# Macaron block: two gated FFNs around an SGU and S5 mixer

A Trainium2 kernel in Tile, and a series of changes to it. Each change is traced through the code, then its result is given.

Weights stream through `raw` tiles of 2048 columns by `nc.sync` DMA, and ScalarE and VectorE split each into a rounded part `hi` and a remainder `lo`, three buffers of each. `job` runs matmuls over k into a two-bank `acc` tile, and its evacuation goes on `pend`; every 512 weight columns `take` calls `tick`, which keeps the splits `LOOK` chunks ahead and spends `credit` on background generators. `at` registers hooks for later ticks, among them `turned`, which transposes a result on TensorE through the two-slot PSUM tag `ms`. The generators `s5_prepare`, `layer_norm`, `sgu` and `s5_mix` interleave their work with the jobs at their yields; `s5_prepare`, `sgu` and `s5_mix` also use `ms`. Dependencies between accesses of a tile are tracked automatically, and `tc.manual_schedule()` keeps the written order.

## The inputs

The reference program's inputs, by name, type and shape:

~~~text
x: float32 [1, 256, 2048]
ffn1_norm: float32 [1, 2048]
ffn1_w_gate: float32 [1, 2048, 5632]
ffn1_w_up: float32 [1, 2048, 5632]
ffn1_w_down: float32 [1, 5632, 2048]
mix_norm: float32 [1, 2048]
w_in: float32 [1, 2048, 3072]
s5_a_re: float32 [1, 64, 64]
s5_a_im: float32 [1, 64, 64]
s5_log_dt: float32 [1, 64]
s5_b_re: float32 [1, 64, 64, 16]
s5_b_im: float32 [1, 64, 64, 16]
s5_c_re: float32 [1, 64, 16, 64]
s5_c_im: float32 [1, 64, 16, 64]
s5_d: float32 [1, 64, 16]
s5_w_glu: float32 [1, 1024, 1024]
s5_b_glu: float32 [1, 1024]
sgu_ln_g: float32 [1, 1024]
sgu_ln_b: float32 [1, 1024]
sgu_w_s: float32 [1, 8, 128, 128]
sgu_b_s: float32 [1, 8, 128]
w_branch_a: float32 [1, 1024, 2048]
w_branch_b: float32 [1, 1024, 2048]
w_gate: float32 [1, 2048, 4096]
b_gate: float32 [1, 4096]
w_out: float32 [1, 2048, 2048]
ffn2_norm: float32 [1, 2048]
ffn2_w_gate: float32 [1, 2048, 5632]
ffn2_w_up: float32 [1, 2048, 5632]
ffn2_w_down: float32 [1, 5632, 2048]
final_norm: float32 [2048]
~~~

## The kernel

This version passes the check below. Parts that the changes do not touch are left out, as marked.

~~~python
import math
from contextlib import ExitStack
import concourse.bass as bass
import concourse.tile as tile
from concourse import mybir
from concourse._compat import with_exitstack
from concourse.masks import make_identity
F32 = mybir.dt.float32
F32R = mybir.dt.float32r
BF16 = mybir.dt.bfloat16
AF = mybir.ActivationFunctionType
ALU = mybir.AluOpType
AX = mybir.AxisListType
PSUM = bass.MemoryType.PSUM
DRAM = bass.MemoryType.DRAM
P = 128
D = 2048
T = 256
DFF = 5632
KD = D // P
KF = DFF // P
EPS = 1e-6
N = 512
SUB = 2048
LOOK = 2
NRAW = 3
NSPL = 3
GROUPS = (4, 4, 3)
MAGIC = 12582912.0
# ... lines 30 to 34 left out
PI_IN = 3.1415925
NPAIR = 32
GP = 8
NG = NPAIR // GP
HALF = (slice(0, 64), slice(64, 128))
WARM = 10
def f(ap):
    return ap.bitcast(F32)
# ... lines 43 to 73 left out
):
    nc = tc.nc
    act, dve, pe, pool = nc.scalar, nc.vector, nc.tensor, nc.gpsimd
    cst = ctx.enter_context(tc.tile_pool(name="cst", bufs=1))
    ev = ctx.enter_context(tc.tile_pool(name="ev", bufs=1))
    wp = ctx.enter_context(tc.tile_pool(name="wp", bufs=1))
    hp = ctx.enter_context(tc.tile_pool(name="hp", bufs=1))
    dr = ctx.enter_context(tc.tile_pool(name="dr", bufs=1, space=DRAM))
    ps = ctx.enter_context(tc.tile_pool(name="ps", bufs=3, space=PSUM))
    ms = ctx.enter_context(tc.tile_pool(name="ms", bufs=2, space=PSUM))
    ctx.enter_context(tc.manual_schedule())
    x_sb = cst.tile([P, 2, D], F32, name="x_sb")
    vec_sb = cst.tile([P, 56], F32, name="vec_sb")
    dsk_sb = cst.tile([P, NPAIR], F32, name="dsk_sb")
    ident = cst.tile([P, P], F32, name="ident")
    eps_t = cst.tile([P, 1], F32, name="eps_t")
    ssq = cst.tile([P, 2, 4], F32, name="ssq")
    rho4 = cst.tile([P, NPAIR], F32, name="rho4")
# ... lines 92 to 94 left out
    def add(w, a=0, n=None):
        chunks.extend(w[i] for i in range(a, w.shape[0] if n is None else a + n))
# ... lines 97 to 120 left out
    NSUB = len(chunks)
    raws, splits = {}, {}
    st = dict(load=0, split=0, sub=0, off=0, tick=0)
    def load_to(i):
        while st["load"] <= min(i, NSUB - 1):
            j = st["load"]
            t = wp.tile([P, SUB], F32, tag="raw", name="raw", bufs=NRAW)
            nc.sync.dma_start(out=t, in_=chunks[j])
            raws[j] = t
            st["load"] += 1
    def split_piece(hi, lo, r, s):
        act.activation(out=hi[:, s], in_=r[:, s], func=AF.Copy)
        dve.tensor_tensor(out=lo[:, s], in0=r[:, s], in1=f(hi[:, s]), op=ALU.subtract)
    def split_to(i, parts=1):
        while st["split"] <= min(i, NSUB - 1):
            j = st["split"]
            load_to(j + NRAW - 1)
            r = raws.pop(j)
            hi = wp.tile([P, SUB], F32R, tag="whi", name="whi", bufs=NSPL)
            lo = wp.tile([P, SUB], F32R, tag="wlo", name="wlo", bufs=NSPL)
            w = SUB // parts
            for p in range(parts):
                split_piece(hi, lo, r, slice(p * w, p * w + w))
            splits[j] = (hi, lo)
            st["split"] += 1
# ... lines 146 to 148 left out
    credit = [0.0, 0.5]
    def at(delta, fn):
        hooks.setdefault(st["tick"] + delta, []).append(fn)
    def flush():
        while pend:
            pend.pop(0)()
    def tick():
# ... lines 156 to 159 left out
        if st["off"] == 0:
            split_to(st["sub"] + LOOK)
            splits.pop(st["sub"] - 1, None)
        credit[0] += credit[1]
# ... lines 164 to 172 left out
    def take(n):
        if st["off"] % N == 0:
            tick()
        hi, lo = splits[st["sub"]]
        a = st["off"]
        st["off"] += n
        if st["off"] == SUB:
            st["off"] = 0
            st["sub"] += 1
        return hi[:, a:a + n], lo[:, a:a + n]
    def drain():
        while fillers:
            for _ in fillers.pop(0):
                pass
    def new_acc():
        return ps.tile([P, 2, N], F32, tag="acc", name="acc")
    def step(acc, lhs, k, first, last):
        hi, lo = take(N)
        for h in range(2):
            t = slice(h * P, h * P + P)
            pe.matmul(acc[:, h, :], lhsT=lhs[:, k, 0, t], rhs=hi, start=first, stop=False)
            pe.matmul(acc[:, h, :], lhsT=lhs[:, k, 0, t], rhs=lo, start=False, stop=False)
            pe.matmul(acc[:, h, :], lhsT=lhs[:, k, 1, t], rhs=hi, start=False, stop=last)
    def job(lhs, kt, evac):
        acc = new_acc()
        for k in range(kt):
            step(acc, lhs, k, k == 0, k == kt - 1)
        pend.append(lambda: evac(acc))
    def ws_pair(rhs, kt, evac):
        acc = new_acc()
        for u in range(2):
            a = acc[:, u, :T]
            for k in range(kt):
                hi, lo = take(P)
                pe.matmul(a, lhsT=hi, rhs=rhs[:, k, 0, :], start=k == 0, stop=False)
                pe.matmul(a, lhsT=hi, rhs=rhs[:, k, 1, :], start=False, stop=False)
                pe.matmul(a, lhsT=lo, rhs=rhs[:, k, 0, :], start=False, stop=k == kt - 1)
        pend.append(lambda: evac(acc))
    def tmp():
        return ev.tile([P, 2, N], F32, tag="t", name="t", bufs=2)
    def small():
        return ev.tile([P, 8], F32, tag="sm", name="sm", bufs=2)
    def split2(dst, src, c=slice(0, T)):
        act.activation(out=dst[:, :, 0, c], in_=src, func=AF.Copy)
        dve.tensor_tensor(out=dst[:, :, 1, c], in0=src, in1=f(dst[:, :, 0, c]), op=ALU.subtract)
    def split_gain(dst, src, g, k):
        act.activation(out=dst[:, 0, :], in_=src, func=AF.Copy, scale=g[:, k:k + 1])
        dve.scalar_tensor_tensor(out=dst[:, 1, :], in0=src, scalar=g[:, k:k + 1],
                                 in1=f(dst[:, 0, :]), op0=ALU.mult, op1=ALU.subtract)
    def turned(src, c0, put):
        for b in range(2):
            q = ms.tile([P, 2, T], F32, tag="ms", name="q")
            for i in range(2):
                for h in range(2):
                    c = c0 + (2 * b + i) * P
                    pe.transpose(q[:, i, h * P:h * P + P], src[:, h, c:c + P], ident)
            put(b, q)
    def turned_dma(src, pl, put, wait):
        tt = tmp()
        for h in range(2):
            dve.transpose(out=tt[:, h, :], in_=src[:, h, :])
        d = dr.tile([P, 2, N], F32, tag="turn", name="turn", bufs=2)
        pool.dma_start(out=d, in_=tt)
        dv = d.rearrange("(a j) h (k b i) -> a b j (h k) i", a=4, b=4, k=4)
        w = pl.tile([P, 2, 4, P], F32, tag="tw", name="w")
        for a in range(4):
            pool.dma_start(out=w.rearrange("p h k (a i) -> p a (h k) i", a=4)[:, a], in_=dv[a])
        def arrived():
            for h in range(2):
                put(slice(h * P, h * P + P), w[:, h])
        at(wait, arrived)
    def rsqrt(dst, q, n, scratch):
        act.activation(out=dst, in_=q, func=AF.Sqrt, scale=1.0 / n, bias=eps_t)
        dve.reciprocal(dst, dst)
        dve.scalar_tensor_tensor(out=scratch, in0=q, scalar=EPS * n, in1=dst,
                                 op0=ALU.add, op1=ALU.mult)
        dve.scalar_tensor_tensor(out=scratch, in0=scratch, scalar=-0.5 / n, in1=dst,
                                 op0=ALU.mult, op1=ALU.mult)
        dve.scalar_tensor_tensor(out=dst, in0=scratch, scalar=1.5, in1=dst,
                                 op0=ALU.add, op1=ALU.mult)
    def square(m, h):
        j = ev.tile([P, N], BF16, tag="junk", name="junk", bufs=1)
        act.activation(out=j, in_=x_sb[:, h, m * N:m * N + N], func=AF.Square,
                       accum_out=ssq[:, h, m:m + 1])
    def rms(hs=slice(0, 2)):
        r = ev.tile([P, 2], F32, tag="rc", name="rc", bufs=2)[:, hs]
        s = small()
        n = hs.stop - hs.start
        dve.tensor_reduce(out=s[:, 0:n], in_=ssq[:, hs, :], axis=AX.X, op=ALU.add)
        rsqrt(r, s[:, 0:n], D, s[:, 2:2 + n])
        return r
    norm = {}
    def new_norm():
        norm["r"] = rms()
    def rc(h):
        return norm["r"][:, h:h + 1]
    def add_residual(acc, m, scale):
        xs = x_sb[:, :, m * N:m * N + N]
        dve.scalar_tensor_tensor(out=xs, in0=acc, scalar=scale, in1=xs, op0=ALU.mult, op1=ALU.add)
    def residual(hT, g, scale):
        def make(m):
            def put(b, q):
                for i in range(2):
                    k = 4 * m + 2 * b + i
                    split_gain(hT[:, k], q[:, i, :], g, k)
            def evac(acc):
                add_residual(acc, m, scale)
                for h in range(2):
                    square(m, h)
                at(2, lambda: turned(x_sb, m * N, put))
                if m == 3:
                    at(4, new_norm)
            return evac
        return make
    def ffn(hT, gp, last_down, begin=None, rates=None):
        state = {}
        def gate_evac(acc):
            s = tmp()
            for h in range(2):
                act.activation(out=s[:, h, :], in_=acc[:, h, :], func=AF.Silu, scale=rc(h))
            state["g"] = s
        def up_evac(gt, j, n):
            def put(b, q):
                split2(gt[:, 4 * j + 2 * b:4 * j + 2 * b + 2], q)
            def evac(acc):
                s = state["g"]
                for h in range(2):
                    dve.scalar_tensor_tensor(out=s[:, h, :], in0=acc[:, h, :], scalar=rc(h), in1=s[:, h, :],
                                             op0=ALU.mult, op1=ALU.mult)
                if j < n - 1:
                    turned_dma(s, gp, lambda c, w: split2(gt[:, 4 * j:4 * j + 4], w, c), 26)
                else:
                    at(2, lambda: turned(s, 0, put))
            return evac
        def down(m):
            return lambda acc: add_residual(acc, m, 0.5)
        for i, n in enumerate(GROUPS):
            gt = gp.tile([P, 16, 2, T], F32R, tag="gt", name="gt")
            if rates:
                credit[1] = rates[i]
            for j in range(n):
                if begin is not None and i == 0 and j == 0:
                    begin(gate_evac, up_evac(gt, j, n))
                    continue
                job(hT, KD, gate_evac)
                job(hT, KD, up_evac(gt, j, n))
            if i == len(GROUPS) - 1:
                last_down(gt, 4 * n)
            else:
                for m in range(4):
                    job(gt, 4 * n, down(m))
    stash_e = dr.tile([2, 2, 4, NPAIR, 64], F32, name="stash_e")
    stash_v = dr.tile([NG, P, 2 * GP * 64], F32, name="stash_v")
    stash_c = dr.tile([NG, P, 2 * GP * 80], F32, name="stash_c")
    stash_g = dr.tile([NG, 16, 2 * GP * 64], F32, name="stash_g")
    stash_t = dr.tile([NG, P, GP * 64], F32, name="stash_t")
    stash_w = dr.tile([NG, P, 2 * GP * 64], F32, name="stash_w")
    u_dr = dr.tile([P, 4, 8, 64], F32, name="u_dr")
    y_dr = dr.tile([P, 4, 8, 64], F32, name="y_dr")
    def s5_prepare():
        pa = tc.alloc_tile_pool(name="pa", bufs=1)
        en = pa.tile([P, 2, 1, NPAIR], F32, name="en")
        an = pa.tile([P, 2, 5, NPAIR], F32, name="an")
        wn = pa.tile([P, 2, 6, NPAIR], F32, name="wn")
        em = pa.tile([64, 2, 4, 64], F32, name="em")
        am = pa.tile([64, 2, 4, 64], F32, name="am")
        pq = tc.alloc_tile_pool(name="pq", bufs=1)
        lc = pq.tile([P, 3, NPAIR], F32, name="lc")
        lm = pq.tile([64, 3, 64], F32, name="lm")
        pool.dma_start(out=lc, in_=s5l)
        pool.dma_start(out=lm, in_=s5m)
        pc = pq.tile([P, 14, NPAIR], F32, name="pc")
        pm = pq.tile([64, 14, 64], F32, name="pm")
        wc = pq.tile([P, NPAIR], F32R, name="wc")
        wm = pq.tile([64, 64], F32R, name="wm")
        L = [dict(r=pc, l=lc, e=en, a=an, w=wc), dict(r=pm, l=lm, e=em, a=am, w=wm)]
        def tt_(o, a, b, op):
            dve.tensor_tensor(out=o, in0=a, in1=b, op=op)
        def arg(x, v):
            return x if isinstance(x, (int, float)) else x(v)
        def R(i):
            return lambda v: v["r"][:, i, :]
        def Lm(i):
            return lambda v: v["l"][:, i, :]
        def A(i, d):
            return lambda v: v["a"][:, i, d, :]
        def E(i, d):
            return lambda v: v["e"][:, i, d, :]
        def tt2(o, a, b, op, vs=L):
            for v in vs:
                tt_(o(v), a(v), b(v), op)
        def ts2(o, a, s1, s2, op0, op1):
            for v in L:
                if s2 is None:
                    dve.tensor_scalar(out=o(v), in0=a(v), scalar1=s1, scalar2=None, op0=op0)
                else:
                    dve.tensor_scalar(out=o(v), in0=a(v), scalar1=s1, scalar2=s2, op0=op0, op1=op1)
        def stt2(o, a, s1, b, op0, op1):
            for v in L:
                dve.scalar_tensor_tensor(out=o(v), in0=a(v), scalar=s1, in1=b(v), op0=op0, op1=op1)
        def act2(o, a, fn, scale=1.0):
            for v in L:
                act.activation(out=o(v), in_=a(v), func=fn, scale=scale)
        def cmul2(o, a, b, vs=L):
            s = [R(9), R(10), R(11), R(12)]
            tt2(s[0], a[0], b[0], ALU.mult, vs)
            tt2(s[1], a[1], b[1], ALU.mult, vs)
            tt2(s[2], a[0], b[1], ALU.mult, vs)
            tt2(s[3], a[1], b[0], ALU.mult, vs)
            tt2(o[0], s[0], s[1], ALU.subtract, vs)
            tt2(o[1], s[2], s[3], ALU.add, vs)
        def exp2(dst, x, r, n):
            W = lambda v: v["w"]
# ... lines 386 to 460 left out
        pb = tc.alloc_tile_pool(name="pb", bufs=1)
        def scratch(n, *dims):
            t = pb.tile([P, GP * 80], F32, tag=f"m{n}", name=f"m{n}")
            w = 1
            for d_ in dims:
                w *= d_
            names = " ".join("abcd"[:len(dims)])
            return t[:, :w].rearrange(f"p ({names}) -> p {names}", **dict(zip("abcd", dims)))
        def product(o_re, o_im, sh, w, b, conj):
# ... lines 470 to 472 left out
            yield
            tt_(o_re, m[0], m[1], ALU.subtract)
            m = [scratch(i, *sh[1:]) for i in range(2)]
            tt_(m[0], w(0), b(1), ALU.mult)
            yield
            tt_(m[1], w(1), b(0), ALU.mult)
            if conj:
                dve.scalar_tensor_tensor(out=o_im, in0=m[0], scalar=-1.0, in1=m[1],
                                         op0=ALU.mult, op1=ALU.subtract)
            else:
                tt_(o_im, m[0], m[1], ALU.add)
            yield
        se = stash_e.rearrange("i l s q p -> i (l s) (q p)")
        def load_par(g):
            t = pb.tile([P, 4, GP, 16], F32, tag="par", name="par", bufs=2)
            pool.dma_start(out=t, in_=s5bc[:, :, g * GP:(g + 1) * GP, :])
            return t
        for g in range(NG):
            gw = slice(g * GP * 64, (g + 1) * GP * 64)
            eb = pb.tile([P, 2, GP * 64], F32, tag="p0", name="eb")
            for i in range(2):
                pool.dma_start(out=eb[:, i, :], in_=se[i, :, gw].unsqueeze(1).to_broadcast([8, 16, GP * 64]))
            bt = pb.tile([P, 2, GP * 64], F32, tag="p1", name="bt")
            pool.dma_start(out=bt, in_=s5bt[:, :, gw])
# ... lines 497 to 501 left out
            vt = pb.tile([P, 2, GP * 64], F32, tag="p2", name="vt")
# ... lines 503 to 508 left out
        for g in range(NG):
            gs = slice(g * GP, (g + 1) * GP)
            par = parn
            if g + 1 < NG:
                parn = load_par(g + 1)
            sh = [P, GP, 5, 16]
            ca = pb.tile([P, 2, GP, 5, 16], F32, tag="ca", name="ca")
            yield from product(ca[:, 0], ca[:, 1], sh,
                               lambda i: an[:, i, :, gs].rearrange("p s q -> p q s").unsqueeze(3).to_broadcast(sh),
                               lambda i: par[:, 2 + i].unsqueeze(2).to_broadcast(sh), True)
            pool.dma_start(out=stash_c[g], in_=ca.rearrange("p i q s c -> p (i q s c)"))
            sb = [P, GP, 16]
            bb = pb.tile([P, 2, GP, 16], F32, tag="bb", name="bb")
            yield from product(bb[:, 0], bb[:, 1], sb, lambda i: en[:, i, 0, gs].unsqueeze(2).to_broadcast(sb),
                               lambda i: par[:, i], False)
            cas = pb.tile([P, GP, 2, 64], F32, tag="p1", name="cas")
            bbs = pb.tile([P, GP, 2, 16], F32, tag="bbs", name="bbs")
            for i in range(2):
                for h in range(2):
                    q = slice(64 * h, 64 * h + 64)
                    o = slice(64 * i, 64 * i + 64)
                    act.activation(out=cas[o, :, h, :], in_=ca[q, i, :, 0:4, :].rearrange("p q s c -> p q (s c)"),
                                   func=AF.Copy)
                    act.activation(out=bbs[o, :, h, :], in_=bb[q, i], func=AF.Copy)
                yield
            gsb = pb.tile([16, 2 * GP, 64], F32, tag="p2", name="gsb")
            for b in range(2):
                q = ms.tile([P, 512], F32, tag="ms", name="q")
                for j in range(4):
                    for h in range(2):
                        o = (2 * j + h) * 64
                        pe.matmul(q[0:16, o:o + 64], lhsT=bbs[:, 4 * b + j, h, :], rhs=cas[:, 4 * b + j, h, :],
                                  start=True, stop=True)
                yield
                act.activation(out=gsb[:, 8 * b:8 * b + 8, :].rearrange("p q x -> p (q x)"), in_=q[0:16, :],
                               func=AF.Copy)
            pool.dma_start(out=stash_g[g], in_=gsb.rearrange("p q x -> p (q x)"))
            tt = pb.tile([P, GP, 64], F32, tag="tt", name="tt")
            pool.memset(tt, 0.0)
            gv = stash_g[g].rearrange("c (q l x) -> c q l x", l=2, x=64)
            for l in range(2):
                for s in range(4):
                    o = 64 * l + 16 * s
                    pool.dma_start(out=tt[o:o + 16, :, 16 * s:64], in_=gv[:, :, l, 0:64 - 16 * s])
            pool.dma_start(out=stash_t[g], in_=tt.rearrange("p q x -> p (q x)"))
            yield
        for g in range(NG):
            gs = slice(g * GP, (g + 1) * GP)
            tab = pb.tile([P, 2, GP, 64], F32, tag="p0", name="tab")
            dve.memset(tab[:, 0, :, 0:1], 1.0)
            dve.memset(tab[:, 1, :, 0:1], 0.0)
            for l in range(6):
                n = 1 << l
                sh = [P, 2, GP, n]
                m0 = scratch(0, 2, GP, n)
                m1 = scratch(1, 2, GP, n)
                w = lambda i: wn[:, i, l, gs].unsqueeze(1).unsqueeze(3).to_broadcast(sh)
                tt_(m0, tab[:, :, :, 0:n], w(0), ALU.mult)
                tt_(m1, tab[:, :, :, 0:n], w(1), ALU.mult)
                if l > 3:
                    yield
                tt_(tab[:, 0, :, n:2 * n], m0[:, 0], m1[:, 1], ALU.subtract)
                tt_(tab[:, 1, :, n:2 * n], m0[:, 1], m1[:, 0], ALU.add)
                if l > 1:
                    yield
            pool.dma_start(out=stash_w[g], in_=tab.rearrange("p i q j -> p (i q j)"))
            yield
        pb.release()
        pa.release()
    def s5_mix(sp, u_all):
        def load_v(g):
            t = sp.tile([P, 2, GP, 64], F32, tag="vt", name="vt")
            pool.dma_start(out=t.rearrange("p i q x -> p (i q x)"), in_=stash_v[g])
            return t
        uv = u_dr.rearrange("(q l c) s k j -> q l s c (k j)", q=4, l=2)
        yv = y_dr.rearrange("(q l c) s k j -> q l s c (k j)", q=4, l=2)
        def load_u(g):
            t = sp.tile([P, GP, 64], F32, tag="u4", name="u4", bufs=2)
            for l in range(2):
                pool.dma_start(out=t[64 * l:64 * l + 64].rearrange("p q j -> p (q j)"), in_=uv[g, l])
            return t
# ... lines 590 to 592 left out
        yT = boxes["yT"] = mxb.tile([P, 4, 8, 64], F32, tag="uy", name="yT")
        xs = sp.tile([P, 2, GP, 65], F32, name="xs")
        dve.memset(xs, 0.0)
        def o_(o, a, b, op):
            dve.tensor_tensor(out=o, in0=a, in1=b, op=op)
        fl = lambda t: t.rearrange("p q j -> p (q j)")
        def load_tab(g):
            t = sp.tile([P, 2, GP, 64], F32, tag="tab", name="tab")
            pool.dma_start(out=t.rearrange("p i q j -> p (i q j)"), in_=stash_w[g])
            d = sp.tile([P, GP, 64], F32, tag="d4", name="d4")
            act.activation(out=d, in_=rho4[:, g * GP:(g + 1) * GP].unsqueeze(2).to_broadcast([P, GP, 64]),
                           func=AF.Copy)
            pool.memset(d[:, :, 0:1], 0.0)
            return t, d
        def load_cm(g):
            t = sp.tile([P, GP, 64], F32, tag="tm", name="tmat")
            pool.dma_start(out=t.rearrange("p q c -> p (q c)"), in_=stash_t[g])
            c = sp.tile([P, 2 * GP * 80], F32, tag="cm", name="cm")
            pool.dma_start(out=c, in_=stash_c[g])
            return t, c.rearrange("p (i q s) -> p i q s", i=2, q=GP)
        tab, d4 = load_tab(0)
        tmat, cm = load_cm(0)
        for _ in range(7):
            yield
        for g in range(NG):
            gs = slice(g * GP, (g + 1) * GP)
            vv = []
            for i in range(2):
                q = ms.tile([P, 512], F32, tag="ms", name="q")
                for j in range(GP):
                    for h in HALF:
                        pe.matmul(q[h, j * 64:j * 64 + 64], lhsT=vT[h, i, j, :], rhs=u4[h, j, :],
                                  start=True, stop=True)
                vv.append(q.rearrange("p (q j) -> p q j", j=64))
                yield
            if g + 1 < NG:
                vT = load_v(g + 1)
                u4n = load_u(g + 1)
            mt = [sp.tile([P, GP, 64], F32, tag=f"r{i}", name=f"r{i}") for i in range(4)]
            co, si = tab[:, 0], tab[:, 1]
            o_(mt[0], vv[0], co, ALU.mult)
            o_(mt[1], vv[1], si, ALU.mult)
# ... lines 635 to 638 left out
            o_(mt[0], mt[0], mt[1], ALU.add)
            o_(mt[1], mt[3], mt[2], ALU.subtract)
            yield
            for i in range(2):
                dve.tensor_tensor_scan(out=fl(mt[i]), data0=fl(d4), data1=fl(mt[i]), initial=0.0,
                                       op0=ALU.mult, op1=ALU.add)
                yield
            o_(mt[2], mt[0], co, ALU.mult)
            o_(mt[3], mt[1], si, ALU.mult)
            yield
            o_(xs[:, 0, :, 1:65], mt[2], mt[3], ALU.subtract)
            o_(mt[2], mt[0], si, ALU.mult)
            yield
            o_(mt[3], mt[1], co, ALU.mult)
            o_(xs[:, 1, :, 1:65], mt[2], mt[3], ALU.add)
            if g + 1 < NG:
                tab, d4 = load_tab(g + 1)
            yield
            yield
            yield
            yield
            q = ms.tile([P, 512], F32, tag="ms", name="q")
            for j in range(GP):
                o = slice(j * 64, j * 64 + 64)
                for h in HALF:
                    pe.matmul(q[h, o], lhsT=tmat[h, j, :], rhs=u4[h, j, :], start=True, stop=False)
                for i in range(2):
                    for h in HALF:
                        pe.matmul(q[h, o], lhsT=cm[h, i, j, 16:80], rhs=xs[h, i, j, 0:64],
                                  start=False, stop=(i == 1))
                if j == GP // 2 - 1:
                    yield
            if g + 1 < NG:
                tmat, cm = load_cm(g + 1)
            yield
            y = sp.tile([P, GP, 64], F32, tag="r0", name="y")
            o_(y, u4, dsk_sb[:, gs].unsqueeze(2).to_broadcast([P, GP, 64]), ALU.mult)
            if g + 1 < NG:
                u4 = u4n
            o_(y, q.rearrange("p (q j) -> p q j", j=64), y, ALU.add)
            act.activation(out=y, in_=y, func=AF.Gelu_apprx_tanh)
            for l in range(2):
                pool.dma_start(out=yv[g, l], in_=y[64 * l:64 * l + 64].rearrange("p q j -> p (q j)"))
# ... lines 682 to 689 left out
    warm = ms.tile([P, 512], F32, tag="ms", name="warm")
    for i in range(WARM):
        pe.matmul(warm[:, :P], lhsT=ident, rhs=ident, start=True, stop=True)
    hd = tc.alloc_tile_pool(name="hd", bufs=1)
    xT = hd.tile([P, KD, T], F32, name="xT")
    act.dma_start(out=vec_sb, in_=vec)
    nc.sync.dma_start(out=xT[:, 0:1, :], in_=xt[:, 0:1, :])
    act.activation(out=ssq[:, 0, 0:1], in_=eps_t, func=AF.Silu)
    r0 = wp.tile([P, SUB], F32, tag="raw", name="raw", bufs=NRAW)
    pieces = [slice(i * N, (i + 1) * N) for i in range(4)]
    for i, s in enumerate(pieces):
        nc.sync.dma_start(out=r0[:, s], in_=chunks[0][:, s])
        if i == 0:
            nc.sync.dma_start(out=xT[:, 1:2, :], in_=xt[:, 1:2, :])
    st["load"] = 1
    for i in range(1, 3):
        nc.sync.dma_start(out=xT[:, 2 * i:2 * i + 2, :], in_=xt[:, 2 * i:2 * i + 2, :])
        load_to(i)
    nc.sync.dma_start(out=xT[:, 6:10, :], in_=xt[:, 6:10, :])
    nc.sync.dma_start(out=xT[:, 10:16, :], in_=xt[:, 10:16, :])
    pool.dma_start(out=dsk_sb, in_=s5d)
    h1 = hp.tile([P, KD, 2, T], F32R, tag="h", name="h1")
    def split_h1(k0):
        for k in (k0, k0 + 1):
            split_gain(h1[:, k], xT[:, k, :], g1, k)
    def begin(ev_g, ev_u):
        acc_g, acc_u = new_acc(), new_acc()
        for k in range(KD):
            for acc in (acc_g, acc_u):
                step(acc, h1, k, k == 0, k == KD - 1)
        pend.append(lambda: ev_g(acc_g))
        pend.append(lambda: ev_u(acc_u))
    hi0 = wp.tile([P, SUB], F32R, tag="whi", name="whi", bufs=NSPL)
    lo0 = wp.tile([P, SUB], F32R, tag="wlo", name="wlo", bufs=NSPL)
    for i, s in enumerate(pieces):
        if i < 2:
            split_gain(h1[:, i], xT[:, i, :], g1, i)
        split_piece(hi0, lo0, r0, s)
    splits[0] = (hi0, lo0)
    st["split"] = 1
    split_h1(2)
    split_to(1, 4)
    split_h1(4)
    split_to(2, 2)
    for i in range(5):
        at(2 + 3 * i, lambda i=i: split_h1(2 * i + 6))
    def first_norm():
        for h in range(2):
            for m in range(4):
                square(m, h)
        new_norm()
        hd.release()
    at(8, lambda: nc.sync.dma_start(out=x_sb, in_=xk))
    at(24, first_norm)
    gp = tc.alloc_tile_pool(name="gp", bufs=1, side="right")
    at(26, lambda: fillers.append(s5_prepare()))
    box2 = {}
    def down_mix(gt, kt):
        drain()
        credit[1] = 0.5
        h2 = box2["h"] = hp.tile([P, KD, 2, T], F32R, tag="h", name="h2")
        mk = residual(h2, g2, 0.5)
        for m in range(4):
            job(gt, kt, mk(m))
    ffn(h1, gp, down_mix, begin, (0.3, 0.35, 0.35))
    gp.release()
    h2 = box2["h"]
    mxa = tc.alloc_tile_pool(name="mxa", bufs=1)
    mb = mxa.tile([P, 2, D], F32, name="mb")
    ybT = mxa.tile([P, 8, 2, T], F32R, tag="yb_ga", name="ybT")
    mxb = tc.alloc_tile_pool(name="mxb", bufs=1)
    u_all = mxb.tile([P, 4, 8, 64], F32, tag="uy", name="u_all")
    sg = tc.alloc_tile_pool(name="sg", bufs=1)
    ws_sb = sg.tile([P, 8, P], F32, name="ws_sb")
    bs_sb = sg.tile([P, 8], F32, name="bs_sb")
    v = sg.tile([P, 2, 1024], F32, name="v")
    ub = sg.tile([P, 2, 1024], F32, name="ub")
    pool.dma_start(out=ws_sb, in_=wst)
    pool.dma_start(out=bs_sb, in_=bst)
    pool.memset(ws_sb[64:128, :, 0:64], 0.0)
    def gelu_to(dst, n):
        def evac(acc):
            for h in range(2):
                act.activation(out=dst[:, h, n * N:n * N + N], in_=acc[:, h, :],
                               func=AF.Gelu_apprx_tanh, scale=rc(h))
        return evac
    def load_bias(i):
        b = ev.tile([P, N], F32, tag="bias", name="bias", bufs=2)
        act.dma_start(out=b, in_=bgr[i:i + 1, :].to_broadcast([P, N]))
        return b
    def layer_norm():
        lng = [load_bias(8), load_bias(10)]
        yield
        stt = sg.tile([P, 2, 2, 6], F32, name="stt")
        mv = sg.tile([P, 2, 2], F32, name="mv")
        rs = sg.tile([P, 2], F32, name="rs")
        nm = sg.tile([P, 2], F32, name="nm")
# ... lines 787 to 792 left out
        for h in range(2):
            dve.scalar_tensor_tensor(out=nm[:, h:h + 1], in0=mv[:, h, 0:1], scalar=-1.0,
                                     in1=rs[:, h:h + 1], op0=ALU.mult, op1=ALU.mult)
            act.activation(out=v[:, h, :], in_=v[:, h, :], func=AF.Identity,
                           scale=rs[:, h:h + 1], bias=nm[:, h:h + 1])
            yield
        for c in range(2):
            s = slice(c * N, c * N + N)
            for b, op in ((lng[2 * c], ALU.mult), (lng[2 * c + 1], ALU.add)):
                for h in range(2):
                    dve.tensor_tensor(out=v[:, h, s], in0=v[:, h, s], in1=b, op=op)
                if c == 0:
                    lng.append(load_bias(9 if op == ALU.mult else 11))
                yield
        yield
    def sgu():
        for c in range(2):
            for n in range(2):
                q = ms.tile([P, 4, P], F32, tag="ms", name="q")
                for i in range(4):
                    hd_ = 4 * c + i
                    pe.matmul(q[:, i, :], lhsT=ws_sb[:, hd_, :], rhs=v[:, n, hd_ * P:hd_ * P + P],
                              start=True, stop=True)
                yield
                for i in range(4):
                    hd_ = 4 * c + i
                    u = ub[:, n, hd_ * P:hd_ * P + P]
                    dve.scalar_tensor_tensor(out=u, in0=q[:, i, :], scalar=bs_sb[:, hd_:hd_ + 1], in1=u,
                                             op0=ALU.add, op1=ALU.mult)
            yield
            yield
            yield
            yield
            turned(ub, c * N, lambda b, q, c=c: split2(ybT[:, 4 * c + 2 * b:4 * c + 2 * b + 2], q))
            yield
    job(h2, KD, gelu_to(v, 0))
    job(h2, KD, gelu_to(v, 1))
    pend.append(lambda: fillers.append(layer_norm()))
    job(h2, KD, gelu_to(ub, 0))
    job(h2, KD, gelu_to(ub, 1))
    pend.append(lambda: fillers.append(sgu()))
    def ua_evac(n):
        def put(b, q):
            m = 2 * n + b
            for i in range(2):
                k = 2 * m + i
                dve.tensor_copy(u_all[:, :, k, :].rearrange("p s j -> p j s"),
                                q[:, i].rearrange("p (j s) -> p j s", s=4))
            pool.dma_start(out=u_dr[:, :, 2 * m:2 * m + 2].rearrange("p s k j -> p s (k j)"),
                           in_=u_all[:, :, 2 * m:2 * m + 2].rearrange("p s k j -> p s (k j)"))
        def evac(acc):
            t = tmp()
            for h in range(2):
                act.activation(out=t[:, h, :], in_=acc[:, h, :], func=AF.Copy, scale=rc(h))
            at(1, lambda: turned(t, 0, put))
        return evac
    boxes = {}
    def start_s5():
        drain()
        sg.release()
        sp = tc.alloc_tile_pool(name="sp", bufs=1)
        boxes["sp"] = sp
        credit[1] = 0.68
        fillers.append(s5_mix(sp, u_all))
    job(h2, KD, ua_evac(0))
    job(h2, KD, ua_evac(1))
    pend.append(lambda: at(2, start_s5))
    biases = {}
    border = [4, 5, 6, 7, 0, 1, 2, 3]
    def next_bias(i):
        p = border.index(i) + 1
        if p < 8:
            biases[border[p]] = load_bias(border[p])
    at(1, lambda: biases.update({4: load_bias(4)}))
    def gate(acc, i, dst):
        t = tmp()
        b = biases.pop(i)
        next_bias(i)
        for h in range(2):
            dve.scalar_tensor_tensor(out=t[:, h, :], in0=acc[:, h, :], scalar=rc(h), in1=b,
                                     op0=ALU.mult, op1=ALU.add)
        act.activation(out=dst, in_=t, func=AF.Sigmoid)
    def cols(t, n):
        return t[:, :, n * N:n * N + N]
    def gb_evac(n):
        return lambda acc: gate(acc, 4 + n, cols(mb, n))
    def bb_evac(n):
        def evac(acc):
            dve.tensor_tensor(out=cols(mb, n), in0=acc, in1=cols(mb, n), op=ALU.mult)
        return evac
# ... lines 883 to 885 left out
    def ga_evac(n):
        def evac(acc):
            if "ga" not in boxes:
                boxes["ga"] = mxa.tile([P, 2, D], F32, tag="yb_ga", name="ga")
            gate(acc, n, cols(boxes["ga"], n))
        return evac
    def split_y():
        drain()
        boxes["sp"].release()
        mxy = boxes["mxy"] = tc.alloc_tile_pool(name="mxy", bufs=1)
        ysp = boxes["ysp"] = mxy.tile([P, 8, 2, T], F32R, name="ysp")
        for k in range(8):
            src = boxes["yT"][:, :, k, :].rearrange("p s j -> p j s")
            d = [ysp[:, k, i].rearrange("p (j s) -> p j s", s=4) for i in range(2)]
            act.activation(out=d[0], in_=src, func=AF.Copy)
            dve.tensor_tensor(out=d[1], in0=src, in1=f(d[0]), op=ALU.subtract)
# ... lines 902 to 906 left out
    mxr = tc.alloc_tile_pool(name="mxr", bufs=1, side="right")
    yas = mxr.tile([P, 8, 2, T], F32R, name="yas")
    def glu_evac(m):
        def evac(acc):
            t = tmp().rearrange("p a b -> p (a b)")[:, :2 * T].rearrange("p (a b) -> p a b", a=2)
            for i in range(2):
                act.activation(out=t[:, i, :], in_=acc[:, i, :T], func=AF.Sigmoid,
                               bias=bglu[:, 2 * m + i:2 * m + i + 1])
            for i in range(2):
                tv = t[:, i].rearrange("p (j s) -> p j s", s=4)
                dve.tensor_tensor(out=tv, in0=tv, in1=yT[:, :, 2 * m + i, :].rearrange("p s j -> p j s"),
                                  op=ALU.mult)
            split2(yas[:, 2 * m:2 * m + 2], t)
        return evac
# ... lines 921 to 926 left out
    mT = hp.tile([P, KD, 2, T], F32R, tag="h", name="mT")
    ga = boxes["ga"]
    def ba_evac(n):
        def put(b, q):
            split2(mT[:, 4 * n + 2 * b:4 * n + 2 * b + 2], q)
        def evac(acc):
            t = tmp()
            dve.tensor_tensor(out=t, in0=acc, in1=cols(ga, n), op=ALU.mult)
            dve.tensor_tensor(out=t, in0=t, in1=cols(mb, n), op=ALU.add)
            at(2, lambda: turned(t, 0, put))
        return evac
# ... lines 938 to 940 left out
    for m in range(4):
        job(mT, KD, lambda acc, m=m: later["mk"](m)(acc))
        if m == 0:
            mxr.release()
            mxa.release()
            h3p = tc.alloc_tile_pool(name="h3p", bufs=1)
            h3 = h3p.tile([P, KD, 2, T], F32R, name="h3")
            later["mk"] = residual(h3, g3, 1.0)
    gp2 = tc.alloc_tile_pool(name="gp2", bufs=1)
    def down_out(gt, kt):
        fin = hp.tile([P, 3, D], F32, tag="h", name="fin")
        xg, gf_sb = fin[:, 0:2, :], fin[:, 2, :]
        pool.dma_start(out=gf_sb, in_=gf.to_broadcast([P, D]))
        def gained(m, h):
            s = slice(m * N, m * N + N)
            dve.tensor_tensor(out=xg[:, h, s], in0=x_sb[:, h, s], in1=gf_sb[:, s], op=ALU.mult)
        def evac(m):
            def go(acc):
                add_residual(acc, m, 0.5)
                for h in range(2):
                    square(m, h)
                for h in range(2):
                    gained(m, h)
                if m == 2:
                    act.activation(out=small()[:, 0:1], in_=eps_t, func=AF.Sqrt)
            return go
# ... lines 967 to 997 left out
_INS = ['xt', 'xk', 'vec', 'gf', 'bgr', 'w1s', 'w1g', 'w1u', 'w1d', 'w_in', 'wst', 'bst', 's5l', 's5m', 's5bt',
# ... lines 999 to 1001 left out
    def wide(w):
        k, n = w.shape
        return w.reshape(k // 512, 4, P, n // N, N).transpose(3, 0, 2, 1, 4).reshape(-1, P, SUB)
    def blocks(w):
        k, n = w.shape
        b = w.reshape(k // P, P, n // P, P).transpose(2, 0, 1, 3).reshape(-1, SUB // P, P, P)
        return b.transpose(0, 2, 1, 3).reshape(-1, P, SUB)
    def cols(a):
        return a.reshape(-1, P).T
    def down(w):
        parts, r = [], 0
        for n in GROUPS:
            parts.append(wide(w[r:r + n * N]))
            r += n * N
        return np.concatenate(parts, axis=0)
    i = {k: np.asarray(a) for k, a in inputs.items()}
    w_in = i['w_in'][0]
    def pairs(a):
        return a.reshape((8, 4, 2) + a.shape[1:]).swapaxes(0, 1).reshape((32, 2) + a.shape[1:])
# ... lines 1021 to 1052 left out
def kernel(**inputs):
# ... lines 1054 to 1061 left out
    for name in _INS:
        a = _np.ascontiguousarray(laid[name])
        arrays[f"in_{name}_dram"] = a
        args.append(nc.dram_tensor(f"in_{name}_dram", a.shape, _mybir.dt.from_np(a.dtype), kind="ExternalInput").ap())
    args.append(nc.dram_tensor("out_0_dram", (P, 2, D), F32, kind="ExternalOutput").ap())
# ... lines 1067 to 1072 left out
~~~

## The check

Each version is built for the chip and then run in the instruction-level simulator with its race detector on. The run must end, and the outputs must be finite and agree with the reference within bounds. A version can fail by a data race (a PSUM bank conflict among them), a semaphore race, a deadlock, NaN or inf, wrong values, a read of memory that it has not written, or a refusal by the build. The simulator fills memory that was never written with NaN and refuses most reads of bytes that still belong to an earlier tile. Tile gives a tile its slot at its first write; tiles of one tag take their slots in the order in which the code first writes them, while other ready work may be reordered; a deadlock over slots is found when the kernel is built.

## Change 1, to the kernel above

~~~diff
--- before.py
+++ after.py
@@ -212,9 +212,9 @@
         return ev.tile([P, 2, N], F32, tag="t", name="t", bufs=2)
     def small():
         return ev.tile([P, 8], F32, tag="sm", name="sm", bufs=2)
-    def split2(dst, src, c=slice(0, T)):
-        act.activation(out=dst[:, :, 0, c], in_=src, func=AF.Copy)
-        dve.tensor_tensor(out=dst[:, :, 1, c], in0=src, in1=f(dst[:, :, 0, c]), op=ALU.subtract)
+    def split2(dst, src):
+        act.activation(out=dst[:, :, 0, :], in_=src, func=AF.Copy)
+        dve.tensor_tensor(out=dst[:, :, 1, :], in0=src, in1=f(dst[:, :, 0, :]), op=ALU.subtract)
     def split_gain(dst, src, g, k):
         act.activation(out=dst[:, 0, :], in_=src, func=AF.Copy, scale=g[:, k:k + 1])
         dve.scalar_tensor_tensor(out=dst[:, 1, :], in0=src, scalar=g[:, k:k + 1],
@@ -227,20 +227,6 @@
                     c = c0 + (2 * b + i) * P
                     pe.transpose(q[:, i, h * P:h * P + P], src[:, h, c:c + P], ident)
             put(b, q)
-    def turned_dma(src, pl, put, wait):
-        tt = tmp()
-        for h in range(2):
-            dve.transpose(out=tt[:, h, :], in_=src[:, h, :])
-        d = dr.tile([P, 2, N], F32, tag="turn", name="turn", bufs=2)
-        pool.dma_start(out=d, in_=tt)
-        dv = d.rearrange("(a j) h (k b i) -> a b j (h k) i", a=4, b=4, k=4)
-        w = pl.tile([P, 2, 4, P], F32, tag="tw", name="w")
-        for a in range(4):
-            pool.dma_start(out=w.rearrange("p h k (a i) -> p a (h k) i", a=4)[:, a], in_=dv[a])
-        def arrived():
-            for h in range(2):
-                put(slice(h * P, h * P + P), w[:, h])
-        at(wait, arrived)
     def rsqrt(dst, q, n, scratch):
         act.activation(out=dst, in_=q, func=AF.Sqrt, scale=1.0 / n, bias=eps_t)
         dve.reciprocal(dst, dst)
@@ -291,7 +277,7 @@
             for h in range(2):
                 act.activation(out=s[:, h, :], in_=acc[:, h, :], func=AF.Silu, scale=rc(h))
             state["g"] = s
-        def up_evac(gt, j, n):
+        def up_evac(gt, j):
             def put(b, q):
                 split2(gt[:, 4 * j + 2 * b:4 * j + 2 * b + 2], q)
             def evac(acc):
@@ -299,10 +285,7 @@
                 for h in range(2):
                     dve.scalar_tensor_tensor(out=s[:, h, :], in0=acc[:, h, :], scalar=rc(h), in1=s[:, h, :],
                                              op0=ALU.mult, op1=ALU.mult)
-                if j < n - 1:
-                    turned_dma(s, gp, lambda c, w: split2(gt[:, 4 * j:4 * j + 4], w, c), 26)
-                else:
-                    at(2, lambda: turned(s, 0, put))
+                at(2, lambda: turned(s, 0, put))
             return evac
         def down(m):
             return lambda acc: add_residual(acc, m, 0.5)
@@ -312,10 +295,10 @@
                 credit[1] = rates[i]
             for j in range(n):
                 if begin is not None and i == 0 and j == 0:
-                    begin(gate_evac, up_evac(gt, j, n))
+                    begin(gate_evac, up_evac(gt, j))
                     continue
                 job(hT, KD, gate_evac)
-                job(hT, KD, up_evac(gt, j, n))
+                job(hT, KD, up_evac(gt, j))
             if i == len(GROUPS) - 1:
                 last_down(gt, 4 * n)
             else:
@@ -532,15 +515,19 @@
                     act.activation(out=bbs[o, :, h, :], in_=bb[q, i], func=AF.Copy)
                 yield
             gsb = pb.tile([16, 2 * GP, 64], F32, tag="p2", name="gsb")
+            gq = []
             for b in range(2):
                 q = ms.tile([P, 512], F32, tag="ms", name="q")
+                gq.append(q)
                 for j in range(4):
                     for h in range(2):
                         o = (2 * j + h) * 64
                         pe.matmul(q[0:16, o:o + 64], lhsT=bbs[:, 4 * b + j, h, :], rhs=cas[:, 4 * b + j, h, :],
                                   start=True, stop=True)
-                yield
-                act.activation(out=gsb[:, 8 * b:8 * b + 8, :].rearrange("p q x -> p (q x)"), in_=q[0:16, :],
+            yield
+            yield
+            for b in range(2):
+                act.activation(out=gsb[:, 8 * b:8 * b + 8, :].rearrange("p q x -> p (q x)"), in_=gq[b][0:16, :],
                                func=AF.Copy)
             pool.dma_start(out=stash_g[g], in_=gsb.rearrange("p q x -> p (q x)"))
             tt = pb.tile([P, GP, 64], F32, tag="tt", name="tt")
@@ -624,7 +611,8 @@
                         pe.matmul(q[h, j * 64:j * 64 + 64], lhsT=vT[h, i, j, :], rhs=u4[h, j, :],
                                   start=True, stop=True)
                 vv.append(q.rearrange("p (q j) -> p q j", j=64))
-                yield
+            yield
+            yield
             if g + 1 < NG:
                 vT = load_v(g + 1)
                 u4n = load_u(g + 1)
@@ -666,8 +654,7 @@
                     for h in HALF:
                         pe.matmul(q[h, o], lhsT=cm[h, i, j, 16:80], rhs=xs[h, i, j, 0:64],
                                   start=False, stop=(i == 1))
-                if j == GP // 2 - 1:
-                    yield
+            yield
             if g + 1 < NG:
                 tmat, cm = load_cm(g + 1)
             yield
@@ -807,17 +794,21 @@
         yield
     def sgu():
         for c in range(2):
+            gq = []
             for n in range(2):
                 q = ms.tile([P, 4, P], F32, tag="ms", name="q")
+                gq.append(q)
                 for i in range(4):
                     hd_ = 4 * c + i
                     pe.matmul(q[:, i, :], lhsT=ws_sb[:, hd_, :], rhs=v[:, n, hd_ * P:hd_ * P + P],
                               start=True, stop=True)
-                yield
+            yield
+            yield
+            for n in range(2):
                 for i in range(4):
                     hd_ = 4 * c + i
                     u = ub[:, n, hd_ * P:hd_ * P + P]
-                    dve.scalar_tensor_tensor(out=u, in0=q[:, i, :], scalar=bs_sb[:, hd_:hd_ + 1], in1=u,
+                    dve.scalar_tensor_tensor(out=u, in0=gq[n][:, i, :], scalar=bs_sb[:, hd_:hd_ + 1], in1=u,
                                              op0=ALU.add, op1=ALU.mult)
             yield
             yield
~~~

The change drops `turned_dma` so that every `up_evac` goes through `turned`, and in `s5_prepare`, `s5_mix` and `sgu` it issues a stage's matmuls together before yielding. Two things are to be checked: whether the two `ms` slots held in `gq` or `vv` across yields can be freed without waiting on a `turned` hook run meanwhile, and whether each evacuation reads the tile its own matmuls wrote.

`ms` has `bufs=2`. Each round of `c` in `sgu` now writes two `ms` tiles into `gq` and passes two yields before VectorE reads `gq[n][:, i, :]`. A round has 7 yields, and `credit[1] = 0.5` pays for one resumption in two ticks, so the second round holds both slots from tick 14 to tick 18 of `sgu`. `job(h2, KD, ua_evac(0))` spans 16 ticks from the queueing of `sgu`, and its `at(1, lambda: turned(t, 0, put))` lands at tick 17 from that queueing, which is 16 or 17 of `sgu`.

There `pe.transpose` needs an `ms` slot and finds 2 of 2 held by `gq`. They free only after the `dve.scalar_tensor_tensor` reads, which the generator writes after the hook. VectorE is strict FIFO (the Trainium skill, "PSUM — Partial Sum Buffer"), and `put`'s `dve.tensor_copy` stands ahead of those reads. Copy waits for transpose, transpose for slot, slot for reads, reads for copy.

For the second place, `gq[b]` and `gq[n]` index the tile appended in the same trip, and `vv` keeps its two in order. The operands are right, but the circle cannot open.

Verdict: it deadlocks.

Result: the version deadlocked.

~~~text
DeadlockException: Deadlock detected!
Tile q_5991 (needed by I-5992, InstMatmult from kernel.py::228) is waiting for a slot of tag 'ms' of pool 'ms' (bufs=2); all of that tag's slots are held by q_5959, q_5964.
Tile whi_6035 (needed by I-6037, InstActivation from kernel.py::132) is waiting for a slot of tag 'whi' (without tag= or offset=, a tile's tag is its name) of pool 'wp' (bufs=3); all of that tag's slots are held by whi_5893, whi_5923, whi_5981.
Tile raw_6063 (needed by I-6064, InstDMACopy from kernel.py::128) is waiting for a slot of tag 'raw' (without tag= or offset=, a tile's tag is its name) of pool 'wp' (bufs=3); all of that tag's slots are held by raw_5921, raw_5979, raw_6033.
If the tiles on a line above must be live at the same time, raise bufs= for their tag or give some of them another tag.
[cut]
~~~

## Change 2, to the kernel above

~~~diff
--- before.py
+++ after.py
@@ -212,9 +212,9 @@
         return ev.tile([P, 2, N], F32, tag="t", name="t", bufs=2)
     def small():
         return ev.tile([P, 8], F32, tag="sm", name="sm", bufs=2)
-    def split2(dst, src, c=slice(0, T)):
-        act.activation(out=dst[:, :, 0, c], in_=src, func=AF.Copy)
-        dve.tensor_tensor(out=dst[:, :, 1, c], in0=src, in1=f(dst[:, :, 0, c]), op=ALU.subtract)
+    def split2(dst, src):
+        act.activation(out=dst[:, :, 0, :], in_=src, func=AF.Copy)
+        dve.tensor_tensor(out=dst[:, :, 1, :], in0=src, in1=f(dst[:, :, 0, :]), op=ALU.subtract)
     def split_gain(dst, src, g, k):
         act.activation(out=dst[:, 0, :], in_=src, func=AF.Copy, scale=g[:, k:k + 1])
         dve.scalar_tensor_tensor(out=dst[:, 1, :], in0=src, scalar=g[:, k:k + 1],
@@ -227,20 +227,6 @@
                     c = c0 + (2 * b + i) * P
                     pe.transpose(q[:, i, h * P:h * P + P], src[:, h, c:c + P], ident)
             put(b, q)
-    def turned_dma(src, pl, put, wait):
-        tt = tmp()
-        for h in range(2):
-            dve.transpose(out=tt[:, h, :], in_=src[:, h, :])
-        d = dr.tile([P, 2, N], F32, tag="turn", name="turn", bufs=2)
-        pool.dma_start(out=d, in_=tt)
-        dv = d.rearrange("(a j) h (k b i) -> a b j (h k) i", a=4, b=4, k=4)
-        w = pl.tile([P, 2, 4, P], F32, tag="tw", name="w")
-        for a in range(4):
-            pool.dma_start(out=w.rearrange("p h k (a i) -> p a (h k) i", a=4)[:, a], in_=dv[a])
-        def arrived():
-            for h in range(2):
-                put(slice(h * P, h * P + P), w[:, h])
-        at(wait, arrived)
     def rsqrt(dst, q, n, scratch):
         act.activation(out=dst, in_=q, func=AF.Sqrt, scale=1.0 / n, bias=eps_t)
         dve.reciprocal(dst, dst)
@@ -291,7 +277,7 @@
             for h in range(2):
                 act.activation(out=s[:, h, :], in_=acc[:, h, :], func=AF.Silu, scale=rc(h))
             state["g"] = s
-        def up_evac(gt, j, n):
+        def up_evac(gt, j):
             def put(b, q):
                 split2(gt[:, 4 * j + 2 * b:4 * j + 2 * b + 2], q)
             def evac(acc):
@@ -299,10 +285,7 @@
                 for h in range(2):
                     dve.scalar_tensor_tensor(out=s[:, h, :], in0=acc[:, h, :], scalar=rc(h), in1=s[:, h, :],
                                              op0=ALU.mult, op1=ALU.mult)
-                if j < n - 1:
-                    turned_dma(s, gp, lambda c, w: split2(gt[:, 4 * j:4 * j + 4], w, c), 26)
-                else:
-                    at(2, lambda: turned(s, 0, put))
+                at(2, lambda: turned(s, 0, put))
             return evac
         def down(m):
             return lambda acc: add_residual(acc, m, 0.5)
@@ -312,10 +295,10 @@
                 credit[1] = rates[i]
             for j in range(n):
                 if begin is not None and i == 0 and j == 0:
-                    begin(gate_evac, up_evac(gt, j, n))
+                    begin(gate_evac, up_evac(gt, j))
                     continue
                 job(hT, KD, gate_evac)
-                job(hT, KD, up_evac(gt, j, n))
+                job(hT, KD, up_evac(gt, j))
             if i == len(GROUPS) - 1:
                 last_down(gt, 4 * n)
             else:
@@ -532,15 +515,19 @@
                     act.activation(out=bbs[o, :, h, :], in_=bb[q, i], func=AF.Copy)
                 yield
             gsb = pb.tile([16, 2 * GP, 64], F32, tag="p2", name="gsb")
+            gq = []
             for b in range(2):
                 q = ms.tile([P, 512], F32, tag="ms", name="q")
+                gq.append(q)
                 for j in range(4):
                     for h in range(2):
                         o = (2 * j + h) * 64
                         pe.matmul(q[0:16, o:o + 64], lhsT=bbs[:, 4 * b + j, h, :], rhs=cas[:, 4 * b + j, h, :],
                                   start=True, stop=True)
-                yield
-                act.activation(out=gsb[:, 8 * b:8 * b + 8, :].rearrange("p q x -> p (q x)"), in_=q[0:16, :],
+            yield
+            yield
+            for b in range(2):
+                act.activation(out=gsb[:, 8 * b:8 * b + 8, :].rearrange("p q x -> p (q x)"), in_=gq[b][0:16, :],
                                func=AF.Copy)
             pool.dma_start(out=stash_g[g], in_=gsb.rearrange("p q x -> p (q x)"))
             tt = pb.tile([P, GP, 64], F32, tag="tt", name="tt")
@@ -624,7 +611,8 @@
                         pe.matmul(q[h, j * 64:j * 64 + 64], lhsT=vT[h, i, j, :], rhs=u4[h, j, :],
                                   start=True, stop=True)
                 vv.append(q.rearrange("p (q j) -> p q j", j=64))
-                yield
+            yield
+            yield
             if g + 1 < NG:
                 vT = load_v(g + 1)
                 u4n = load_u(g + 1)
@@ -666,8 +654,7 @@
                     for h in HALF:
                         pe.matmul(q[h, o], lhsT=cm[h, i, j, 16:80], rhs=xs[h, i, j, 0:64],
                                   start=False, stop=(i == 1))
-                if j == GP // 2 - 1:
-                    yield
+            yield
             if g + 1 < NG:
                 tmat, cm = load_cm(g + 1)
             yield
@@ -807,13 +794,17 @@
         yield
     def sgu():
         for c in range(2):
+            gq = []
             for n in range(2):
                 q = ms.tile([P, 4, P], F32, tag="ms", name="q")
+                gq.append(q)
                 for i in range(4):
                     hd_ = 4 * c + i
                     pe.matmul(q[:, i, :], lhsT=ws_sb[:, hd_, :], rhs=v[:, n, hd_ * P:hd_ * P + P],
                               start=True, stop=True)
-                yield
+            yield
+            yield
+            for n in range(2):
                 for i in range(4):
                     hd_ = 4 * c + i
                     u = ub[:, n, hd_ * P:hd_ * P + P]
~~~

The change replaces `turned_dma` with `turned` throughout `ffn`, and regroups the matmuls of `s5_prepare`, `s5_mix` and `sgu` ahead of their evacuations. Two things are to be checked: whether the `q` read in the second `n` loop of `sgu` is the tile written for that `n`, and whether `ms` tiles held across yields can be freed without waiting on a `turned` hook run meanwhile.

In `sgu` the first `n` loop binds `q` twice: for `n` = 0 to the product with `v[:, 0, ...]`, then for `n` = 1 to the product with `v[:, 1, ...]`. Both tiles go into `gq`, but the second loop never indexes it; it reads `in0=q[:, i, :]`. After the first loop `q` is the `n` = 1 tile in both trips. So `ub[:, 0, ...]`, tokens 0 to 127, is gated by the sums of tokens 128 to 255, in both rounds of `c`, while `ub[:, 1, ...]` gets its own.

On slots, the `n` = 0 tile has no reader left, so its release depends on its matmuls alone. `sgu` therefore holds one of the two `ms` slots across its yields, and a `turned` hook of `ua_evac` can use the other, each `put` preceding the next tile's transposes. In `s5_mix` both `vv` slots are held, but `gb_evac`, `bb_evac` and `ga_evac` write no `ms` tile. In `s5_prepare` `gq` holds both slots over two yields, so there the answer turns on where the ticks fall.

Slots govern waiting, not the operand. The wrong `ub` goes through `turned` into `ybT`, and all its values are finite.

Verdict: it gives wrong values.

Result: the version gave wrong values.

~~~text
output 0 (1, 256, 2048): relative error 9.705e-01 (under 2e-2 is asked for); farthest at (0, 69, 416): -19.06494140625 for 32.03429412841797
~~~

## Change 3, to the kernel above

~~~diff
--- before.py
+++ after.py
@@ -212,9 +212,9 @@
         return ev.tile([P, 2, N], F32, tag="t", name="t", bufs=2)
     def small():
         return ev.tile([P, 8], F32, tag="sm", name="sm", bufs=2)
-    def split2(dst, src, c=slice(0, T)):
-        act.activation(out=dst[:, :, 0, c], in_=src, func=AF.Copy)
-        dve.tensor_tensor(out=dst[:, :, 1, c], in0=src, in1=f(dst[:, :, 0, c]), op=ALU.subtract)
+    def split2(dst, src):
+        act.activation(out=dst[:, :, 0, :], in_=src, func=AF.Copy)
+        dve.tensor_tensor(out=dst[:, :, 1, :], in0=src, in1=f(dst[:, :, 0, :]), op=ALU.subtract)
     def split_gain(dst, src, g, k):
         act.activation(out=dst[:, 0, :], in_=src, func=AF.Copy, scale=g[:, k:k + 1])
         dve.scalar_tensor_tensor(out=dst[:, 1, :], in0=src, scalar=g[:, k:k + 1],
@@ -227,20 +227,6 @@
                     c = c0 + (2 * b + i) * P
                     pe.transpose(q[:, i, h * P:h * P + P], src[:, h, c:c + P], ident)
             put(b, q)
-    def turned_dma(src, pl, put, wait):
-        tt = tmp()
-        for h in range(2):
-            dve.transpose(out=tt[:, h, :], in_=src[:, h, :])
-        d = dr.tile([P, 2, N], F32, tag="turn", name="turn", bufs=2)
-        pool.dma_start(out=d, in_=tt)
-        dv = d.rearrange("(a j) h (k b i) -> a b j (h k) i", a=4, b=4, k=4)
-        w = pl.tile([P, 2, 4, P], F32, tag="tw", name="w")
-        for a in range(4):
-            pool.dma_start(out=w.rearrange("p h k (a i) -> p a (h k) i", a=4)[:, a], in_=dv[a])
-        def arrived():
-            for h in range(2):
-                put(slice(h * P, h * P + P), w[:, h])
-        at(wait, arrived)
     def rsqrt(dst, q, n, scratch):
         act.activation(out=dst, in_=q, func=AF.Sqrt, scale=1.0 / n, bias=eps_t)
         dve.reciprocal(dst, dst)
@@ -291,7 +277,7 @@
             for h in range(2):
                 act.activation(out=s[:, h, :], in_=acc[:, h, :], func=AF.Silu, scale=rc(h))
             state["g"] = s
-        def up_evac(gt, j, n):
+        def up_evac(gt, j):
             def put(b, q):
                 split2(gt[:, 4 * j + 2 * b:4 * j + 2 * b + 2], q)
             def evac(acc):
@@ -299,10 +285,7 @@
                 for h in range(2):
                     dve.scalar_tensor_tensor(out=s[:, h, :], in0=acc[:, h, :], scalar=rc(h), in1=s[:, h, :],
                                              op0=ALU.mult, op1=ALU.mult)
-                if j < n - 1:
-                    turned_dma(s, gp, lambda c, w: split2(gt[:, 4 * j:4 * j + 4], w, c), 26)
-                else:
-                    at(2, lambda: turned(s, 0, put))
+                at(2, lambda: turned(s, 0, put))
             return evac
         def down(m):
             return lambda acc: add_residual(acc, m, 0.5)
@@ -312,10 +295,10 @@
                 credit[1] = rates[i]
             for j in range(n):
                 if begin is not None and i == 0 and j == 0:
-                    begin(gate_evac, up_evac(gt, j, n))
+                    begin(gate_evac, up_evac(gt, j))
                     continue
                 job(hT, KD, gate_evac)
-                job(hT, KD, up_evac(gt, j, n))
+                job(hT, KD, up_evac(gt, j))
             if i == len(GROUPS) - 1:
                 last_down(gt, 4 * n)
             else:
@@ -624,7 +607,8 @@
                         pe.matmul(q[h, j * 64:j * 64 + 64], lhsT=vT[h, i, j, :], rhs=u4[h, j, :],
                                   start=True, stop=True)
                 vv.append(q.rearrange("p (q j) -> p q j", j=64))
-                yield
+            yield
+            yield
             if g + 1 < NG:
                 vT = load_v(g + 1)
                 u4n = load_u(g + 1)
@@ -666,8 +650,7 @@
                     for h in HALF:
                         pe.matmul(q[h, o], lhsT=cm[h, i, j, 16:80], rhs=xs[h, i, j, 0:64],
                                   start=False, stop=(i == 1))
-                if j == GP // 2 - 1:
-                    yield
+            yield
             if g + 1 < NG:
                 tmat, cm = load_cm(g + 1)
             yield
~~~

The change removes `turned_dma`, sends every `up_evac` through `turned`, and moves yields in `s5_mix` to after both `vv` matmul groups and after the output matmuls. Two things are to be checked: whether both `ms` slots held by `vv` across two yields can be freed without waiting on a `turned` hook, and whether `turned` fills each part of `gt` before the down jobs read it.

`vv` holds both `ms` slots over two yields, after which VectorE reads them in `o_(mt[0], vv[0], co, ALU.mult)` and its neighbours. `ua_evac(1)` registers its `turned` with `at(1, ...)`; `start_s5` comes one tick later by `at(2, start_s5)` and drains `sgu` first. Meanwhile `gb_evac` and `ga_evac` use `gate`, `tmp` and `load_bias`, and `bb_evac` is one multiply; none of them takes an `ms` tile. `split_y` opens with `drain()`, so `s5_mix` ends before `ba_evac` can register a `turned`. No hook stands between the held tiles and their reads. The moved output yields hold one tile.

Each `up_evac` now registers `at(2, lambda: turned(s, 0, put))`, whose two `put` calls fill four k of `gt`. The tightest part is the last `j`: k 12 to 15 for `n` = 4, 8 to 11 for `n` = 3. Its hook fires two ticks after the evacuation, at one tick per `step`, so the writes come in code before the down job's step 8. In `s5_prepare` and `sgu`, as printed, one `q` at a time crosses a yield, leaving `turned` a slot. The tracked read-after-write then orders the fill.

Verdict: it passes the check.

Result: the version passed the check.

## Change 4, to the kernel above

~~~diff
--- before.py
+++ after.py
@@ -231,12 +231,12 @@
         tt = tmp()
         for h in range(2):
             dve.transpose(out=tt[:, h, :], in_=src[:, h, :])
-        d = dr.tile([P, 2, N], F32, tag="turn", name="turn", bufs=2)
-        pool.dma_start(out=d, in_=tt)
-        dv = d.rearrange("(a j) h (k b i) -> a b j (h k) i", a=4, b=4, k=4)
+        d = dr.tile([4, 32, 2, 4, P], F32, tag="turn", name="turn", bufs=2)
+        dv = d.rearrange("b j h k (a i) -> a j (h k) b i", a=4)
+        for a in range(4):
+            pool.dma_start(out=dv[a], in_=tt[32 * a:32 * a + 32].rearrange("j h (k b i) -> j (h k) b i", k=4, b=4))
         w = pl.tile([P, 2, 4, P], F32, tag="tw", name="w")
-        for a in range(4):
-            pool.dma_start(out=w.rearrange("p h k (a i) -> p a (h k) i", a=4)[:, a], in_=dv[a])
+        pool.dma_start(out=w.rearrange("p h k t -> p (h k t)"), in_=d.rearrange("b j h k t -> (b j) (h k t)"))
         def arrived():
             for h in range(2):
                 put(slice(h * P, h * P + P), w[:, h])
@@ -596,26 +596,21 @@
         def o_(o, a, b, op):
             dve.tensor_tensor(out=o, in0=a, in1=b, op=op)
         fl = lambda t: t.rearrange("p q j -> p (q j)")
-        def load_tab(g):
-            t = sp.tile([P, 2, GP, 64], F32, tag="tab", name="tab")
-            pool.dma_start(out=t.rearrange("p i q j -> p (i q j)"), in_=stash_w[g])
-            d = sp.tile([P, GP, 64], F32, tag="d4", name="d4")
-            act.activation(out=d, in_=rho4[:, g * GP:(g + 1) * GP].unsqueeze(2).to_broadcast([P, GP, 64]),
-                           func=AF.Copy)
-            pool.memset(d[:, :, 0:1], 0.0)
-            return t, d
-        def load_cm(g):
-            t = sp.tile([P, GP, 64], F32, tag="tm", name="tmat")
-            pool.dma_start(out=t.rearrange("p q c -> p (q c)"), in_=stash_t[g])
-            c = sp.tile([P, 2 * GP * 80], F32, tag="cm", name="cm")
-            pool.dma_start(out=c, in_=stash_c[g])
-            return t, c.rearrange("p (i q s) -> p i q s", i=2, q=GP)
-        tab, d4 = load_tab(0)
-        tmat, cm = load_cm(0)
-        for _ in range(7):
-            yield
         for g in range(NG):
             gs = slice(g * GP, (g + 1) * GP)
+            tab = sp.tile([P, 2, GP, 64], F32, tag="tab", name="tab")
+            pool.dma_start(out=tab.rearrange("p i q j -> p (i q j)"), in_=stash_w[g])
+            tmat = sp.tile([P, GP, 64], F32, tag="tm", name="tmat")
+            pool.dma_start(out=tmat.rearrange("p q c -> p (q c)"), in_=stash_t[g])
+            cm = sp.tile([P, 2 * GP * 80], F32, tag="cm", name="cm")
+            pool.dma_start(out=cm, in_=stash_c[g])
+            cm = cm.rearrange("p (i q s) -> p i q s", i=2, q=GP)
+            d4 = sp.tile([P, GP, 64], F32, tag="d4", name="d4")
+            act.activation(out=d4, in_=rho4[:, gs].unsqueeze(2).to_broadcast([P, GP, 64]), func=AF.Copy)
+            pool.memset(d4[:, :, 0:1], 0.0)
+            if g == 0:
+                for _ in range(7):
+                    yield
             vv = []
             for i in range(2):
                 q = ms.tile([P, 512], F32, tag="ms", name="q")
@@ -651,10 +646,6 @@
             yield
             o_(mt[3], mt[1], co, ALU.mult)
             o_(xs[:, 1, :, 1:65], mt[2], mt[3], ALU.add)
-            if g + 1 < NG:
-                tab, d4 = load_tab(g + 1)
-            yield
-            yield
             yield
             yield
             q = ms.tile([P, 512], F32, tag="ms", name="q")
@@ -668,8 +659,6 @@
                                   start=False, stop=(i == 1))
                 if j == GP // 2 - 1:
                     yield
-            if g + 1 < NG:
-                tmat, cm = load_cm(g + 1)
             yield
             y = sp.tile([P, GP, 64], F32, tag="r0", name="y")
             o_(y, u4, dsk_sb[:, gs].unsqueeze(2).to_broadcast([P, GP, 64]), ALU.mult)
~~~

The change moves the block rearrangement in `turned_dma` from the read of `d` to its writes, and loads `tab`, `tmat`, `cm` and `d4` at the top of each `s5_mix` iteration. Two things are to be checked: whether `w` receives the same element order through the new `d` layout, and whether each single-slot refill waits only on readers of the previous group that are already issued.

`dve.transpose` works in 32×32 blocks, so `tt[32a+j, h, 128k+32b+i]` holds `src[32a+i, h, 128k+32b+j]`. Each of the four new writes sends `tt[32 * a:32 * a + 32]`, ordered `j (h k) b i`, to `dv[a]`, which is `d[b, j, h, k, 32a+i]`. The single read copies `(b j) (h k t)` to partition `p` = 32b+j, so `w[32b+j, h, k, 32a+i]` is the wanted transposed element. The partition is dim 0 of both SBUF operands. `d` is a pool tile, so the read carries a tracked wait on all four writes; the Trainium skill ("DMA: Bandwidth & Descriptors") says the queue alone would not order them.

At the top of group g+1, `tab` waits on the `co` and `si` products, `d4` on the two scans, and `tmat` and `cm` on the output matmuls of group g. All of those are written in the previous iteration, ahead of the refill, and none needs a group g+1 load. For g = 0 the slots are empty and seven yields follow. Each refill waits only on earlier work, so the loop advances.

Verdict: it passes the check.

Result: the version passed the check.

## Change 5, on top of change 3

~~~diff
--- before.py
+++ after.py
@@ -607,8 +607,7 @@
                         pe.matmul(q[h, j * 64:j * 64 + 64], lhsT=vT[h, i, j, :], rhs=u4[h, j, :],
                                   start=True, stop=True)
                 vv.append(q.rearrange("p (q j) -> p q j", j=64))
-            yield
-            yield
+                yield
             if g + 1 < NG:
                 vT = load_v(g + 1)
                 u4n = load_u(g + 1)
@@ -650,7 +649,8 @@
                     for h in HALF:
                         pe.matmul(q[h, o], lhsT=cm[h, i, j, 16:80], rhs=xs[h, i, j, 0:64],
                                   start=False, stop=(i == 1))
-            yield
+                if j == GP // 2 - 1:
+                    yield
             if g + 1 < NG:
                 tmat, cm = load_cm(g + 1)
             yield
@@ -680,10 +680,8 @@
     act.activation(out=ssq[:, 0, 0:1], in_=eps_t, func=AF.Silu)
     r0 = wp.tile([P, SUB], F32, tag="raw", name="raw", bufs=NRAW)
     pieces = [slice(i * N, (i + 1) * N) for i in range(4)]
-    for i, s in enumerate(pieces):
+    for s in pieces:
         nc.sync.dma_start(out=r0[:, s], in_=chunks[0][:, s])
-        if i == 0:
-            nc.sync.dma_start(out=xT[:, 1:2, :], in_=xt[:, 1:2, :])
     st["load"] = 1
     for i in range(1, 3):
         nc.sync.dma_start(out=xT[:, 2 * i:2 * i + 2, :], in_=xt[:, 2 * i:2 * i + 2, :])
@@ -711,9 +709,8 @@
     splits[0] = (hi0, lo0)
     st["split"] = 1
     split_h1(2)
-    split_to(1, 4)
+    split_to(1)
     split_h1(4)
-    split_to(2, 2)
     for i in range(5):
         at(2 + 3 * i, lambda i=i: split_h1(2 * i + 6))
     def first_norm():
~~~

The change restores the per-group yields in `s5_mix`, simplifies the start-up loop that loads `r0`, and splits chunk 1 whole while leaving chunk 2 to later calls. Two things are to be checked: whether every slice of `xT` read by `split_gain` is loaded by some remaining DMA, and whether `split_to` in `tick` fills each `splits` entry before `take` reads it.

`xT` has `KD` = 16 slices. The DMAs left are `xT[:, 0:1, :]`; then, for `i` = 1 and 2, `xT[:, 2 * i:2 * i + 2, :]`, slices 2 to 5; then `xT[:, 6:10, :]` and `xT[:, 10:16, :]`. That makes 1 + 4 + 4 + 6 = 15 slices. Slice 1 came only from the `xT[:, 1:2, :]` load under `if i == 0:`, which is gone. The start-up loop still runs `split_gain(h1[:, i], xT[:, i, :], g1, i)` for `i < 2`, so at `i` = 1 ScalarE's copy reads `xT[:, 1, :]`, 256 columns that no instruction writes.

For the second place, `splits[0]` is set by hand and `split_to(1)` sets entry 1 whole, with `parts` at its default. The first `take` finds `st["off"]` at 0 and `tick` calls `split_to(st["sub"] + LOOK)`, that is `split_to(2)`, before `splits[st["sub"]]` is looked up. Every later chunk is split two chunks ahead in the same way.

The splits are in order; the read of the unwritten `xT` slice comes before the first job's matmuls and stops the version there.

Verdict: it reads memory that it has not written, or goes out of bounds.

Result: the version read memory that it had not written, or went out of bounds.

~~~text
RuntimeError: Attempt to read data for sbuf tensor xT_111 (id: 13) accessed memory that's uninitialized
~~~
